# A change to a kernel

A Trainium2 kernel in Tile. Each change is traced through the code before it is run; then its result is given, and at the end why.

## The inputs

From the reference program:

~~~python
D_MODEL = 1024
BATCH = 1
SEQ = 512
DEPTH = 1
PLE_DIM = 256
EPS = 1e-6
NEG_INF = -1e30
N_Q_HEADS = 8
N_KV_HEADS = 2
HEAD_DIM = 64
Q_PER_KV = N_Q_HEADS // N_KV_HEADS
WINDOW = 128
BLOCK = 128
LRU_WIDTH = D_MODEL
LRU_BLOCKS = 8
LRU_BLOCK_DIM = LRU_WIDTH // LRU_BLOCKS
CONV_WIDTH = 4
LRU_C = 8.0
PEER_HEADS = 8
PEER_KEYS = 128
PEER_N_EXPERTS = PEER_KEYS * PEER_KEYS
PEER_QDIM = 256
PEER_HALF = PEER_QDIM // 2
PEER_TOPK = 16
PEER_CHUNK = 128
Q_W = N_Q_HEADS * HEAD_DIM
KV_W = N_KV_HEADS * HEAD_DIM
SPLIT_POINTS = (Q_W, Q_W + KV_W, Q_W + 2 * KV_W, Q_W + 2 * KV_W + LRU_WIDTH,
                Q_W + 2 * KV_W + 2 * LRU_WIDTH, Q_W + 2 * KV_W + 2 * LRU_WIDTH + D_MODEL)
IN_WIDTH = Q_W + 2 * KV_W + 2 * LRU_WIDTH + 2 * D_MODEL
kernel_name = "hybrid_swa_rglru_peer_block"
_drawn_inputs = setup_inputs
def setup_inputs(seed: int = 0) -> dict:
    key = jax.random.key(seed)
    ks = jax.random.split(key, 32)
    L, D = DEPTH, D_MODEL
    nrm = lambda k, shape, s: jax.random.normal(k, shape, jnp.float32) * s
    a0 = jax.random.uniform(ks[10], (L, LRU_WIDTH), jnp.float32, 0.9, 0.999)
    return {
        "x": nrm(ks[0], (BATCH, SEQ, D), 1.0),
        "p": nrm(ks[1], (L, BATCH, SEQ, PLE_DIM), 1.0),
        "norm_mix_g": 1.0 + nrm(ks[2], (L, D), 0.02),
        "w_in": nrm(ks[3], (L, D, IN_WIDTH), D ** -0.5),
        "attn_sink": nrm(ks[4], (L, N_Q_HEADS), 0.5),
        "conv_w": nrm(ks[5], (L, CONV_WIDTH, LRU_WIDTH), CONV_WIDTH ** -0.5),
        "conv_b": nrm(ks[6], (L, LRU_WIDTH), 0.02),
        "lru_wa": nrm(ks[7], (L, LRU_BLOCKS, LRU_BLOCK_DIM, LRU_BLOCK_DIM), LRU_BLOCK_DIM ** -0.5),
        "lru_ba": nrm(ks[8], (L, LRU_WIDTH), 0.02),
        "lru_wx": nrm(ks[9], (L, LRU_BLOCKS, LRU_BLOCK_DIM, LRU_BLOCK_DIM), LRU_BLOCK_DIM ** -0.5),
        "lru_bx": nrm(ks[11], (L, LRU_WIDTH), 0.02),
        "lru_lambda": jnp.log(a0) - jnp.log1p(-a0),
        "w_up_attn": nrm(ks[12], (L, Q_W, D), Q_W ** -0.5),
        "w_up_lru": nrm(ks[13], (L, LRU_WIDTH, D), LRU_WIDTH ** -0.5),
        "w_o": nrm(ks[14], (L, D, D), D ** -0.5),
        "norm_ffn_g": 1.0 + nrm(ks[15], (L, D), 0.02),
        "peer_wq": nrm(ks[16], (L, D, PEER_HEADS * PEER_QDIM), D ** -0.5),
        "peer_k1": nrm(ks[17], (L, PEER_KEYS, PEER_HALF), PEER_HALF ** -0.5),
        "peer_k2": nrm(ks[18], (L, PEER_KEYS, PEER_HALF), PEER_HALF ** -0.5),
        "peer_u": nrm(ks[19], (L, PEER_N_EXPERTS, D), D ** -0.5),
        "peer_v": nrm(ks[20], (L, PEER_N_EXPERTS, D), PEER_HEADS ** -0.5),
        "norm_ple_g": 1.0 + nrm(ks[21], (L, D), 0.02),
        "ple_w_gate": nrm(ks[22], (L, D, D), D ** -0.5),
        "ple_w_proj": nrm(ks[23], (L, PLE_DIM, D), PLE_DIM ** -0.5),
        "final_g": 1.0 + nrm(ks[24], (D,), 0.02),
    }
def setup_inputs(seed=0):
    import zlib
    import numpy as np
    out = dict(_drawn_inputs(seed))
    spreads = {}
    factors = {'norm_mix_g': 3.489,
     'attn_sink': 29.846,
     'lru_ba': 8.0,
     'lru_bx': 8.0,
     'norm_ple_g': 64.0,
     'final_g': 8.143,
     'conv_b': 3.363,
     'norm_ffn_g': 8.0}
    for name, (base, spread) in spreads.items():
        noise = np.random.default_rng([zlib.crc32(name.encode()), seed]).standard_normal(out[name].shape)
        drawn = base * np.exp(spread * noise) if base else spread * noise
        out[name] = __import__('jax').numpy.asarray(drawn.astype(out[name].dtype))
    for name, factor in factors.items():
        out[name] = (out[name] * factor).astype(out[name].dtype)
    return out
~~~

## The kernel

This version passes the check below. Parts that the changes do not touch are left out, as marked.

~~~python
import math
from contextlib import ExitStack
import concourse.bass as bass
import concourse.tile as tile
from concourse import mybir
# ... lines 6 to 11 stand in the diff
OP = mybir.AluOpType
AX = mybir.AxisListType
S, D = 512, 1024
NT = S // 128
KD = D // 128
EPS = 1e-6
NEG = -1e30
# ... lines 19 to 28 stand in the diff
IB = 4
@with_exitstack
def trunk_kernel(ctx: ExitStack, tc: tile.TileContext, x, xT, pT, small, sinkb, rows, w_in, w_ua, w_ul,
                 w_ab, w_o, w_q, k12, uT, vP, uN, w_pg, w_pp, out):
    nc = tc.nc
    G = ctx.enter_context(tc.tile_pool(name="glob", bufs=1))
    wsx = ExitStack()
    WS = wsx.enter_context(tc.tile_pool(name="wstream", bufs=2))
    DR = ctx.enter_context(tc.tile_pool(name="dram", bufs=1, space=bass.MemoryType.DRAM))
    PSUM = bass.MemoryType.PSUM
    ps_pool = [None]
    def bank(tag, bufs):
        return ps_pool[0].tile([128, 512], F32, name="b" + tag, tag=tag, bufs=bufs)
    def split(pool, src, n, tag, lo_eng=None, bufs=2):
        hi = pool.tile([128, n], F32R, name=tag + "h", tag=tag + "h", bufs=bufs)
        lo = pool.tile([128, n], F32R, name=tag + "l", tag=tag + "l", bufs=bufs)
        nc.scalar.activation(hi, src, AF.Copy)
        (lo_eng or nc.gpsimd).tensor_tensor(lo, src, hi.bitcast(F32), OP.subtract)
        return hi, lo
    def wload(src, lo_eng=None):
        raw = WS.tile([128, 1024], F32, name="wr", tag="wr", bufs=NWR)
        nc.sync.dma_start(raw, src)
        return split(WS, raw, 1024, "w", lo_eng)
    def mm3(ps, lh, ll, rh, rl, first, last):
        nc.tensor.matmul(ps, lh, rh, start=first, stop=False)
        nc.tensor.matmul(ps, lh, rl, start=False, stop=False)
        nc.tensor.matmul(ps, ll, rh, start=False, stop=last)
    sm = G.tile([128, 72], F32, name="sm")
    nc.scalar.dma_start(sm, small)
# ... lines 58 to 65 left out
    nc.vector.tensor_scalar(ident, iota, part, None, op0=OP.is_equal)
    def row_of(j):
        return bass.AP(tensor=rows.tensor, offset=rows.offset + j * D, ap=[[0, 128], [1, D]])
    def rstd_of(pool, srcs, tag, junks, parts=False):
# ... lines 70 to 73 left out
        if parts:
# ... lines 75 to 77 left out
            nc.vector.tensor_tensor(ssq, sq[0], sq[1], OP.add)
# ... lines 79 to 81 left out
        nc.vector.tensor_scalar(ms, ssq, 1.0 / D, EPS, op0=OP.mult, op1=OP.add)
        nc.vector.tensor_scalar(y, ms.bitcast(I32), 1, None, op0=OP.logical_shift_right)
        nc.vector.tensor_scalar(y, y, -1.0, float(0x5F3759DF), op0=OP.mult, op1=OP.add)
        yf = y.bitcast(F32)
        for c in (-3.0, -12.0, -768.0):
# ... lines 87 to 91 left out
            nc.vector.scalar_tensor_tensor(yf, t, c, yf, op0=OP.add, op1=OP.mult)
        nc.vector.tensor_scalar(o, yf, -1.0 / 8192, None, op0=OP.mult)
        return o
    def norm_tile(pool, src, row, xn, hi, lo, tag, pst):
        r = rstd_of(pool, [src], tag, [xn])
        nc.vector.scalar_tensor_tensor(xn, src, r, row, op0=OP.mult, op1=OP.mult)
        transposed(xn, hi, lo, pst)
    def transposed(xn, hi, lo, pst):
        for q in range(2):
            ps = bank(*pst)
# ... lines 102 to 104 left out
            o = slice(4 * q, 4 * q + 4)
            nc.scalar.activation(hi[:, o], pv, AF.Copy)
            nc.vector.tensor_tensor(lo[:, o], pv, hi[:, o].bitcast(F32), OP.subtract)
    wdram = DR.tile([128, TD // GRP, 128 * GRP], F32, name="wdram")
    hdram = DR.tile([NT, 128, D], F32, name="hdram")
    ppdram = DR.tile([NT, 128, D], F32, name="ppdram")
    gdram = DR.tile([KD, 2, 128, S], F32, name="gdram")
    pre = ExitStack()
    X = pre.enter_context(tc.tile_pool(name="xn", bufs=1))
    xh = X.tile([128, KD, S], F32R, name="xh")
    xl = X.tile([128, KD, S], F32R, name="xl")
    ath = X.tile([128, 4, S], F32R, name="ath")
    atl = X.tile([128, 4, S], F32R, name="atl")
    rech = X.tile([128, KD, S], F32R, name="rech")
    recl = X.tile([128, KD, S], F32R, name="recl")
    psa = pre.enter_context(tc.tile_pool(name="psa", bufs=1, space=PSUM))
    ps_pool[0] = psa
    PJ, AT, RI = ("pj", 3), ("at", 3), ("ri", 2)
    F_AT = {0: 6, 1: 3, 2: 3, 3: 3, 4: 1}
    plan = [("kqv", c) for c in range(6)]
    fill = [(c, j) for c in range(KD) for j in range(2)]
    for r in range(NT + 1):
        x0, x1, o0, o1 = 2 * r, 2 * r + 1, 2 * r - 2, 2 * r - 1
        n = F_AT[r]
        here = [("fill",) + fill.pop(0) for _ in range(n)]
# ... lines 130 to 166 left out
    def proj(ps):
        wh, wl = w_next()
# ... lines 169 to 171 left out
    with tc.tile_pool(name="xin", bufs=1) as XI:
# ... lines 173 to 196 left out
    with tc.tile_pool(name="att", bufs=1) as A, tc.tile_pool(name="lru", bufs=1) as L:
# ... lines 198 to 219 left out
        first = [bank(*PJ), bank(*PJ)]
# ... lines 221 to 235 left out
        ps = bank(*PJ)
# ... lines 237 to 239 left out
        ps = bank(*AT)
        for t in range(NT):
            ts = slice(t * 128, (t + 1) * 128)
# ... lines 243 to 269 left out
        def a_exp(n, i):
            _, kw, _, _ = kspan(n)
# ... lines 272 to 281 left out
        def a_pt(n, i):
            jp, g = divmod(i, 2)
            kb0, _, _, _ = kspan(n)
# ... lines 285 to 294 left out
        def a_out(n):
            kb0, _, tq, _ = kspan(n)
            pth, ptl = pts.pop(n)
            for g in range(2):
                po = bank(*AT)
# ... lines 300 to 340 left out
        def l_split(n):
            wr = L.tile([128, 256], F32, name="abr", tag="abr", bufs=2)
            nc.sync.dma_start(wr, w_ab[n])
            cs[n] = split(L, wr, 256, "ab", nc.vector) + split(L, xc[n], S, "c", nc.vector)
        def l_gates(n):
            wh, wl, ch, cl = cs.pop(n)
# ... lines 347 to 366 left out
        def l_scan(n):
# ... lines 368 to 370 left out
            nc.vector.tensor_tensor_scan(th, a, i, 0.0, OP.mult, OP.add)
        def l_gproj(n):
            pgs_[n] = bank(*PJ)
            proj(pgs_[n])
        def l_gelu(n):
            a, i, th = gt.pop(n)
            nc.scalar.activation(a, pgs_.pop(n), AF.Gelu_apprx_tanh)
            nc.vector.tensor_tensor(th, th, a, OP.mult)
            hsc[n] = th
        def l_rec(n):
            hs = hsc.pop(n)
            nc.scalar.activation(rech[:, n, :], hs, AF.Copy)
            nc.vector.tensor_tensor(recl[:, n, :], hs, rech[:, n, :].bitcast(F32), OP.subtract)
        def f_proj(c, j):
            ps = bank(*PJ)
            proj(ps)
            g = L.tile([128, S], F32, name="gf", tag="gf", bufs=2)
            nc.scalar.activation(g, ps, AF.Copy)
            nc.scalar.dma_start(gdram[c, j], g)
        run = {"l_proj": l_proj, "l_gproj": l_gproj, "fill": f_proj, "a_score": a_score, "a_exp": a_exp, "a_pt": a_pt,
               "a_out": a_out, "l_conv": l_conv, "l_split": l_split, "l_exp": l_exp, "l_scan": l_scan,
               "l_gelu": l_gelu, "l_rec": l_rec, "l_gates": l_gates}
        with tc.manual_schedule(engines={mybir.EngineType.Activation, mybir.EngineType.PE}):
            for op in plan[6:]:
                run[op[0]](*op[1:])
    R = ExitStack()
    M = R.enter_context(tc.tile_pool(name="mrg", bufs=1, side="right"))
    mh = M.tile([128, KD, S], F32R, name="mh")
    ml = M.tile([128, KD, S], F32R, name="ml")
# ... lines 400 to 402 left out
    with tc.tile_pool(name="mrgt", bufs=1) as MT:
        for c in range(KD):
            gt_ = MT.tile([128, 2, S], F32, name="gt", tag="gt", bufs=2)
            nc.sync.dma_start(gt_, gdram[c].rearrange("j p s -> p j s"))
            nc.scalar.activation(gt_, gt_, AF.Sigmoid)
            gs = [gt_[:, 0], gt_[:, 1]]
            raw = MT.tile([128, 512], F32, name="uar", tag="uar", bufs=2)
            nc.sync.dma_start(raw, w_ua[c])
            wh, wl = split(MT, raw, 512, "ua", nc.vector, bufs=1)
            pa = bank(*RI)
            for k in range(4):
                w = slice(k * 128, (k + 1) * 128)
                mm3(pa, wh[:, w], wl[:, w], ath[:, k, :], atl[:, k, :], k == 0, k == 3)
            wh, wl = w_next()
            pl = bank(*AT)
            for k in range(KD):
                w = slice(k * 128, (k + 1) * 128)
                mm3(pl, wh[:, w], wl[:, w], rech[:, k, :], recl[:, k, :], k == 0, k == KD - 1)
            nc.vector.tensor_tensor(gs[0], pa, gs[0], OP.mult)
            nc.vector.tensor_tensor(gs[1], pl, gs[1], OP.mult)
            nc.vector.tensor_tensor(gs[0], gs[0], gs[1], OP.add)
            nc.scalar.activation(mh[:, c, :], gs[0], AF.Copy)
            nc.vector.tensor_tensor(ml[:, c, :], gs[0], mh[:, c, :].bitcast(F32), OP.subtract)
    for t in range(NT):
        nc.scalar.dma_start(h_t[t], x[t * 128:(t + 1) * 128, :])
    pre.close()
    ctx_u = ExitStack()
    psu = ctx_u.enter_context(tc.tile_pool(name="psu", bufs=1, space=PSUM))
    psb = ExitStack()
    ps_pool[0] = psb.enter_context(tc.tile_pool(name="psb", bufs=1, space=PSUM))
    GB, HB = ("g", 4), ("h", 2)
    pos = [bank(*GB) for _ in range(NT)]
    for kp in range(4):
        wh, wl = wload(w_o[0, kp], nc.vector if kp % 2 else None)
        for kk in range(2):
            k = 2 * kp + kk
            w = slice(kk * 512, (kk + 1) * 512)
            for t in range(NT):
                ts = slice(t * 128, (t + 1) * 128)
                mm3(pos[t], mh[:, k, ts], ml[:, k, ts], wh[:, w], wl[:, w], k == 0, k == KD - 1)
    for t in range(NT):
        o = h_t[t][:, 0:512]
        nc.vector.tensor_tensor(o, pos[t], o, OP.add)
    for kp in range(4):
        raw = WS.tile([128, 1024], F32, name="wr", tag="wr", bufs=NWR)
        nc.sync.dma_start(raw, w_o[1, kp])
        rv = raw.rearrange("p (k c) -> p k c", k=2)
        o = slice(2 * kp, 2 * kp + 2)
        nc.scalar.activation(woh[:, o], rv, AF.Copy)
        nc.vector.tensor_tensor(wol[:, o], rv, woh[:, o].bitcast(F32), OP.subtract)
    DN = ExitStack()
    Q = DN.enter_context(tc.tile_pool(name="xn2", bufs=1))
    x2h = Q.tile([128, KD, S], F32R, name="x2h")
    x2l = Q.tile([128, KD, S], F32R, name="x2l")
    x2t = Q.tile([128, D], F32, name="x2t")
    with tc.tile_pool(name="nrm2", bufs=1) as T:
        row = T.tile([128, D], F32, name="row")
        nc.sync.dma_start(row, row_of(1))
        pr = T.tile([128, 2 * S], F32, name="pr")
        nc.scalar.dma_start(pr, pT)
        ph, pl = split(T, pr, 2 * S, "p", nc.vector, bufs=1)
        wpr = T.tile([128, 2 * D], F32, name="wpr")
        nc.scalar.dma_start(wpr, w_pp)
        wph, wpl = split(T, wpr, 2 * D, "wp", nc.vector, bufs=1)
        for t in range(NT):
            ts = slice(t * 128, (t + 1) * 128)
            ps = bank(*GB)
            for k in range(KD):
                mm3(ps, mh[:, k, ts], ml[:, k, ts], woh[:, k, :], wol[:, k, :], k == 0, k == KD - 1)
            o = h_t[t][:, 512:]
            nc.vector.tensor_tensor(o, ps, o, OP.add)
            nc.sync.dma_start(hdram[t], h_t[t])
            xn = x2t if t < NTG else T.tile([128, D], F32, name="hn", tag="hn", bufs=2)
            norm_tile(T, h_t[t], row, xn, x2h[:, :, ts], x2l[:, :, ts], "b", HB)
        for t in range(NT):
            for q in range(2):
                pp = bank(*GB)
                for k in range(2):
                    a = slice(k * S + t * 128, k * S + t * 128 + 128)
                    w = slice(k * D + q * 512, k * D + q * 512 + 512)
                    mm3(pp, ph[:, a], pl[:, a], wph[:, w], wpl[:, w], k == 0, k == 1)
                po = T.tile([128, 512], F32, name="po", tag="po", bufs=2)
                nc.scalar.activation(po, pp, AF.Copy)
                nc.sync.dma_start(ppdram[t, :, q * 512:(q + 1) * 512], po)
    R.close()
    actp = ctx.enter_context(tc.tile_pool(name="actp", bufs=1, side="right"))
    ug = actp.tile([128, 128], I32, name="ug")
    vg = actp.tile([128, 128], I32, name="vg")
# ... lines 491 to 498 stand in the diff
        for k in range(KD):
            c = slice(k * 128, (k + 1) * 128)
            mm3(ps, wh[:, c], wl[:, c], x2h[:, k, NTG * 128:], x2l[:, k, NTG * 128:], k == 0, k == KD - 1)
        u_gelu(e, ps)
    def u_gelu(e, ps):
        if AHEAD <= e < AHEAD + EXTRA:
            a = actx.tile([128, TD], F32, name="actx", tag="actx", bufs=EXTRA)
        else:
            a = actp.tile([128, TD], F32, name="act", tag="act", bufs=AHEAD)
        nc.scalar.activation(a, ps, AF.Gelu_apprx_tanh)
        acts[e] = a
    with tc.tile_pool(name="topk", bufs=1, side="right") as T:
        vals = T.tile([128, NT, 16, 16], F32, name="vals")
# ... lines 512 to 579 stand in the diff
                        c, w = L["cand"][:, h, :], L["cand2"][:, h, :]
                        nc.vector.max(top[t][:, h, 0:8], c)
                        nc.vector.max_index(posu[t][:, h, 0:8], top[t][:, h, 0:8], c)
                        nc.vector.match_replace(w, top[t][:, h, 0:8], c, -3.0e38)
# ... lines 584 to 641 stand in the diff
                    nc.vector.tensor_copy(vg, f)
                    return
# ... lines 644 to 656 stand in the diff
            t, q = NTG + n // 32, n % 32
            kind = PAT[n % len(PAT)]
            tr, trn = trs[t], trns[t]
            am = ams[n] = T2.tile([128, 4, 128], F32, name="am", tag="am" + kind, bufs=3 if kind == "P" else 2)
            for j, c in enumerate(range(4 * q, 4 * q + 4)):
                if kind == "A":
                    nc.scalar.activation(am[:, j, :], iota, AF.Abs, bias=trn[:, 0, c:c + 1])
                    nc.scalar.activation(am[:, j, :], am[:, j, :], AF.Relu, scale=trn[:, 1, c:c + 1],
                                         bias=tr[:, 2, c:c + 1])
                else:
                    (nc.vector if kind == "D" else nc.gpsimd).tensor_scalar(
                        am[:, j, :], iota, tr[:, 0, c:c + 1], tr[:, 2, c:c + 1], op0=OP.is_equal, op1=OP.mult)
        def b_make(n):
            t, q = NTG + n // 32, n % 32
            bm = bms[n] = T2.tile([128, 4, 128], F32, name="bm", tag="bm", bufs=4)
            nc.vector.tensor_tensor(bm, iota[:, None, :].to_broadcast([128, 4, 128]),
                                    trs[t][:, 1, 4 * q:4 * q + 4, None].to_broadcast([128, 4, 128]), OP.is_equal)
        def w_make(n):
            am, bm = ams.pop(n), bms.pop(n)
            pw = bank(*GB)
            for j in range(4):
                nc.tensor.matmul(pw[:, j * 128:(j + 1) * 128], am[:, j, :], bm[:, j, :], start=True, stop=True)
            tk = 4 * n
            if tk % GRP == 0:
                wst[0] = T2.tile([128, 128, GRP], F32, name="wst", tag="wst", bufs=2)
            o = tk % GRP
            nc.scalar.activation(wst[0][:, :, o:o + 4], pw.rearrange("p (t i) -> p i t", t=4), AF.Copy)
            if o + 4 == GRP:
                parts = [(0, IB), (IB, 128)] if n == NGRP - 1 else [(0, 128)]
# ... lines 686 to 724 stand in the diff
                for m in range(n, min(n + 7, NGRP)):
                    if m // 32 <= limit and m not in begun and m - n <= lead[PAT[m % len(PAT)]]:
                        begun.add(m)
                        a_make(m)
            nb = 0
            for n in range(NGRP):
                q, k = n % 32, n // 32
                have = k + (not later[k] and k + 1 < NTD)
                start(n, have)
# ... lines 734 to 743 stand in the diff
    psb.close()
    psy = ctx_u.enter_context(tc.tile_pool(name="psy", bufs=1, space=PSUM, reuse_waits="tile"))
    E = ctx.enter_context(tc.tile_pool(name="dense", bufs=1, side="right", reuse_waits="tile"))
    NG = 4
    def row_tile(name, tag, bufs):
        return E.tile([128, D], F32, name=name, tag=tag, bufs=bufs)
    vflat = vP.rearrange("a b d -> (a b) d")
    fetched = {}
    def g_fetch(j):
        src, idx, k = (uN, ug, j) if j < 128 else (vflat, vg, j - 128)
        b = row_tile("gb", "gb", NG)
        nc.gpsimd.indirect_dma_start(out=b, out_offset=None, in_=src,
                                     in_offset=bass.IndirectOffsetOnAxis(ap=idx[:, k:k + 1], axis=0))
        fetched[j] = b
    def g_use(j):
        b = fetched.pop(j)
        k = j % 128
        if j < 128:
            nc.vector.scalar_tensor_tensor(scr, b, 1.0, x2t, op0=OP.mult, op1=OP.mult, accum_out=dots[:, k:k + 1])
            if k == 127:
                nc.scalar.activation(cg, dots, AF.Gelu_apprx_tanh)
                nc.vector.tensor_tensor(cg, cg, gg, OP.mult)
        elif k == 0:
            nc.vector.tensor_scalar(yg, b, cg[:, 0:1], None, op0=OP.mult)
        else:
            nc.vector.scalar_tensor_tensor(yg, b, cg[:, k:k + 1], yg, op0=OP.mult, op1=OP.add)
    ys = [[psy.tile([128, 512], F32, name="y", tag="y", bufs=6) for _ in range(2)] for _ in range(NTD)]
    vs, vrs, hs, wts = {}, {}, {}, {}
    def wt_load(i):
        w = E.tile([128, TD // GRP, IB, GRP], F32, name="wt", tag="wt", bufs=2)
        nc.sync.dma_start(w.rearrange("p g i t -> p g (i t)"), wdram[:, :, i * IB * GRP:(i + 1) * IB * GRP])
        wts[i] = w
# ... lines 776 to 779 left out
    def v_split(e):
        vr = vrs.pop(e)
        vs[e] = split(E, vr, D, "v", nc.vector if e + AHEAD < 128 or e % 2 else nc.gpsimd)
    def h_make(e):
        a = acts.pop(e)
        hf = E.tile([128, TD], F32, name="hf", tag="hf", bufs=2)
        nc.vector.tensor_tensor(hf.rearrange("p (g t) -> p g t", t=GRP), a.rearrange("p (g t) -> p g t", t=GRP),
                                wts[e // IB][:, :, e % IB, :], OP.mult)
        hs[e] = split(E, hf, TD, "hx", nc.vector)
    def v_mm(e, t):
        (hh_, hl_), (vh, vl) = hs[e], vs[e]
        ts = slice(t * 128, (t + 1) * 128)
        for q in range(2):
            d = slice(q * 512, (q + 1) * 512)
            mm3(ys[t][q], hh_[:, ts], hl_[:, ts], vh[:, d], vl[:, d], e == 0, e == 127)
    def pw_load(c):
        raw = PW.tile([128, 1024], F32, name="wgr", tag="wgr", bufs=2)
        nc.sync.dma_start(raw, w_pg[c])
        nc.scalar.activation(wgh[:, c, :], raw, AF.Copy)
        nc.vector.tensor_tensor(wgl[:, c, :], raw, wgh[:, c, :].bitcast(F32), OP.subtract)
    def rate(e):
        return min(256, int(2.6 * (e + 1) - 1.4 * max(0, e + AHEAD - 127) - 1.3 * min(EXTRA, e + 1)))
    hs2, pjs, x3s, pgs = {}, {}, {}, {}
    def p_load(t):
        hs2[t] = row_tile("hh", "gb", NG)
        nc.sync.dma_start(hs2[t], hdram[t])
    def p_norm(t):
        h = hs2[t]
        if t < NTG:
            nc.vector.tensor_tensor(h, yg, h, OP.add)
        else:
            for q in range(2):
                d = slice(q * 512, (q + 1) * 512)
                nc.vector.tensor_tensor(h[:, d], ys[t - NTG][q], h[:, d], OP.add)
# ... lines 814 to 817 left out
    def p_trans(t):
        hn, hi, lo = x3s[t]
        transposed(hn, hi, lo, ("u", 2))
    def p_gate(t):
        _, hi, lo = x3s[t]
        pjs[t] = row_tile("pj", "vr", 4)
        nc.gpsimd.dma_start(pjs[t], ppdram[t])
        for q in range(2):
            d = slice(q * 512, (q + 1) * 512)
            pg = psy.tile([128, 512], F32, name="pg", tag="y", bufs=6)
            for k in range(KD):
                mm3(pg, hi[:, k, :], lo[:, k, :], wgh[:, k, d], wgl[:, k, d], k == 0, k == KD - 1)
            pgs[t, q] = pg
    def p_out(t):
        h = hs2[t]
        o = row_tile("o", "scr", 1)
        halves = [slice(q * 512, (q + 1) * 512) for q in range(2)]
        for q, d in enumerate(halves):
            sg = E.tile([128, 512], F32, name="sg2", tag="sg2", bufs=2)
            nc.scalar.activation(sg, pgs[t, q], AF.Sigmoid)
            nc.vector.tensor_tensor(sg, pjs[t][:, d], sg, OP.mult)
            nc.vector.tensor_tensor(h[:, d], h[:, d], sg, OP.add)
        r = rstd_of(E, [h[:, d] for d in halves], "d", [o[:, d] for d in halves], parts=True)
        for q, d in enumerate(halves):
            nc.vector.scalar_tensor_tensor(o[:, d], h[:, d], r, fgb[:, d], op0=OP.mult, op1=OP.mult)
            (nc.scalar if q else nc.sync).dma_start(out[t * 128:(t + 1) * 128, d], o[:, d])
    def v_tail():
        a, b, c = range(NTG, NT)
# ... lines 846 to 853 left out
        p_norm(b)
        p_trans(a)
        p_out(0)
        p_gate(a)
        p_norm(c)
        p_trans(b)
        p_out(a)
        p_gate(b)
        p_trans(c)
        p_out(b)
        p_gate(c)
        p_out(c)
# ... lines 866 to 875 stand in the diff
        cg = E.tile([128, 128], F32, name="cg")
        g0 = g1 = 0
        for e in range(128):
            if e % IB == 0 and e + IB < 128:
                wt_load(e // IB + 1)
            if e + 1 < 128:
                v_load(e + 2)
                v_split(e + 1)
                h_make(e + 1)
            if EXTRA <= e + 1 and e + AHEAD + 1 < 128:
                u_load(e + AHEAD + 1)
            if EXTRA <= e and e + AHEAD < 128:
                u_tile(e + AHEAD)
            if e + AHEAD == 127:
                DN.close()
                wsx.close()
                PW = ctx.enter_context(tc.tile_pool(name="plew", bufs=1))
                wgh = PW.tile([128, 8, 1024], F32R, name="wgh")
                wgl = PW.tile([128, 8, 1024], F32R, name="wgl")
                row = PW.tile([128, D], F32, name="row")
                fgb = PW.tile([128, D], F32, name="fgb")
            if e + AHEAD > 127 and (e + AHEAD) % 3 == 0 and (e + AHEAD - 128) // 3 < 8:
                pw_load((e + AHEAD - 128) // 3)
            for j in range(g0, rate(e)):
                g_fetch(j)
            for j in range(g1, g0):
                g_use(j)
            g1, g0 = g0, rate(e)
            if e == 119:
                nc.sync.dma_start(row, row_of(2))
                nc.sync.dma_start(fgb, row_of(3))
            if e == 120:
                for t in range(NT):
                    p_load(t)
            if e == 123:
                p_norm(0)
            if e < 126:
                for t in range(NTD):
                    v_mm(e, t)
        v_tail()
    ctx_u.close()
def _layout(inp):
# ... lines 918 to 920 left out
    def cols(v):
        return v.reshape(8, 128).T
# ... lines 923 to 927 left out
    o["xT"] = c(a["x"][0].T.reshape(KD, 128, S).transpose(1, 0, 2)).reshape(128, KD * S)
    o["pT"] = c(a["p"][0, 0].T.reshape(2, 128, S).transpose(1, 0, 2)).reshape(128, 2 * S)
    conv_w = a["conv_w"][0].T.reshape(8, 128, 4).transpose(1, 0, 2).reshape(128, 32)
    o["small"] = c(np.concatenate([cols(a[n][0]) for n in ("conv_b", "lru_ba", "lru_bx", "lru_lambda")] + [conv_w, cols(a["norm_mix_g"][0])],
# ... lines 932 to 942 left out
    o["w_q"] = ctiles(a["peer_wq"][0])
    o["k12"] = c(np.concatenate([a["peer_k1"][0].T, a["peer_k2"][0].T], axis=1))
    u = a["peer_u"][0]
    o["uT"] = c(u.reshape(128, 128, 8, 128).transpose(1, 3, 2, 0)).reshape(128, 128, 1024)
# ... lines 947 to 951 left out
def kernel(**inputs):
# ... lines 953 to 961 left out
    out = nc.dram_tensor("out_0_dram", (S, D), F32, kind="ExternalOutput").ap()
# ... lines 963 to 965 left out
    return r.results[0]["out_0_dram"].reshape(1, S, D)
~~~

## The check

Each version is built for the chip and then run in the instruction-level simulator with its race detector on. The run must end, and the outputs must be finite and agree with the reference within bounds. A version can fail by a data race, a semaphore race, a deadlock, NaN or inf, wrong values, a read of memory that it has not written, or a refusal by the build. The simulator fills memory that was never written with NaN and refuses most reads of bytes that still belong to an earlier tile. Tile gives a tile its slot at its first write; tiles of one tag take their slots in the order in which the code first writes them, while other ready work may be reordered; a deadlock over slots is found when the kernel is built. The race detector takes semaphore waits and drains, with what follows from them, as order. Queue order serves between TensorE's matmuls and transposes, except in the row-tile case below; on another engine it does not order a compute instruction's write after an earlier compute instruction's read, whatever the distance. It also counts as data races, when nothing orders them, two engines on one PSUM bank and 32-partition quadrant, reads included; two matmuls from different row tiles of one tiling mode into one bank and quadrant; and two Pool instructions in which different Q7 cores both read or both write the same 16 partitions, the cores being counted from each operand's start partition. A wait on an engine's compute instruction covers its earlier compute instructions. Most reads of SBUF or PSUM bytes last written under another tensor's name are refused, padding included.

## Change 1, to the kernel above

~~~diff
--- before.py
+++ after.py
@@ -6,6 +6,7 @@
 from concourse._compat import with_exitstack
 F32 = mybir.dt.float32
 F32R = mybir.dt.float32r
+BF16 = mybir.dt.bfloat16
 I32 = mybir.dt.int32
 U32 = mybir.dt.uint32
 AF = mybir.ActivationFunctionType
@@ -19,10 +20,10 @@
 NTG = 1
 NTD = NT - NTG
 TD = NTD * 128
-PAT = "DPPADPDP"
-EXTRA = 5
-AHEAD = 24
-F0, F1 = 5, 3
+PAT = "DPADPDAP"
+EXTRA = 3
+AHEAD = 20
+N4, F0 = 20, 4
 NCAND = 80
 NWR = 3
 GRP = 32
@@ -491,8 +492,15 @@
     gg = actp.tile([128, 128], F32, name="gg")
     actx = DN.enter_context(tc.tile_pool(name="actx", bufs=1))
     acts, us = {}, {}
+    uraw = {}
+    def u_raw(e):
+        uraw[e] = WS.tile([128, 1024], F32, name="wr", tag="wr", bufs=NWR)
+        nc.sync.dma_start(uraw[e], uT[e])
+    def u_split(e):
+        us[e] = split(WS, uraw.pop(e), 1024, "w", nc.vector)
     def u_load(e):
-        us[e] = wload(uT[e], nc.vector)
+        u_raw(e)
+        u_split(e)
     def u_tile(e):
         wh, wl = us.pop(e)
         ps = psu.tile([128, 512], F32, name="u", tag="u", bufs=2)[:, :TD]
@@ -512,68 +520,34 @@
         idxu = T.tile([128, NT, 16, 16], U32, name="idxu")
         x2f = T.tile([128, KD, TD], F32, name="x2f")
         order = list(range(NTG, NT)) + list(range(NTG))
-        tx = ExitStack()
-        T1 = tx.enter_context(tc.tile_pool(name="topk1", bufs=1, side="right"))
-        kr = T1.tile([128, 256], F32, name="kr")
-        nc.sync.dma_start(kr, k12)
-        k_h, k_l = split(T1, kr, 256, "k12", bufs=1)
-        for hh in range(16):
-            wh, wl = wload(w_q[hh])
-            ps = bank(*GB)
-            for k in range(KD):
-                c = slice(k * 128, (k + 1) * 128)
-                mm3(ps, wh[:, c], wl[:, c], x2h[:, k, :], x2l[:, k, :], k == 0, k == KD - 1)
-            qh2 = T1.tile([128, S], F32R, name="qh2", tag="qh2", bufs=2)
-            ql2 = T1.tile([128, S], F32R, name="ql2", tag="ql2", bufs=2)
-            nc.scalar.activation(qh2, ps, AF.Copy)
-            nc.vector.tensor_tensor(ql2, ps, qh2.bitcast(F32), OP.subtract)
-            pk = bank(*HB)
-            kk = slice((hh % 2) * 128, (hh % 2) * 128 + 128)
-            for t in order:
-                ts = slice(t * 128, (t + 1) * 128)
-                mm3(pk[:, ts], qh2[:, ts], ql2[:, ts], k_h[:, kk], k_l[:, kk], True, True)
-            sc = T1.tile([128, S], F32, name="sc", tag="sc", bufs=2)
-            nc.scalar.activation(sc, pk, AF.Copy)
-            for t in order:
-                s = sc[:, t * 128:(t + 1) * 128]
-                v, ix = vals[:, t, hh, :], idxu[:, t, hh, :]
-                w = T1.tile([128, 128], F32, name="mr", tag="mr", bufs=4)
-                nc.vector.max(v[:, 0:8], s)
-                nc.vector.max_index(ix[:, 0:8], v[:, 0:8], s)
-                nc.vector.match_replace(w, v[:, 0:8], s, -3.0e38)
-                nc.vector.max(v[:, 8:16], w)
-                nc.vector.max_index(ix[:, 8:16], v[:, 8:16], w)
-            if 4 <= hh < 4 + KD:
-                k = hh - 4
-                nc.vector.tensor_tensor(x2f[:, k], x2h[:, k, NTG * 128:].bitcast(F32),
-                                        x2l[:, k, NTG * 128:].bitcast(F32), OP.add)
-        tx.close()
-        tx = ExitStack()
-        T2 = tx.enter_context(tc.tile_pool(name="topk2", bufs=1, side="right", reuse_waits="tile"))
-        wst, top, posu, gs, trs, trns = {}, {}, {}, {}, {}, {}
+        top, posu, gs, trs, trns = {}, {}, {}, {}, {}
         def small(name, dt=F32):
-            return T2.tile([128, 128], dt, name=name, tag=name, bufs=1)
-        def topk2(t):
+            return T.tile([128, 128], dt, name=name, tag=name, bufs=1)
+        def topk2(t, cuts=((0, 8),)):
             steps = []
             do = steps.append
             L = {}
-            def begin():
-                L["idf"] = T2.tile([128, 16, 16], F32, name="idf", tag="idf", bufs=1)
-                nc.vector.tensor_copy(L["idf"], idxu[:, t])
-                L["ii"] = L["idf"].rearrange("p (h z) k -> p h z k", z=2)
-                vv = vals[:, t].rearrange("p (h z) k -> p h z k", z=2)
-                cand = L["cand"] = T2.tile([128, 8, NCAND], F32, name="cand", tag="cand", bufs=1)
-                L["cand2"] = T2.tile([128, 8, NCAND], F32, name="cand2", tag="cand2", bufs=1)
-                nc.vector.tensor_tensor(cand[:, :, 0:16], vv[:, :, 1, :], vv[:, :, 0, 0:1].to_broadcast([128, 8, 16]),
-                                        OP.add)
-                for a in range(1, 8):
-                    nc.vector.tensor_tensor(cand[:, :, 8 + 8 * a:16 + 8 * a], vv[:, :, 1, 0:8],
-                                            vv[:, :, 0, a:a + 1].to_broadcast([128, 8, 8]), OP.add)
-                nc.vector.tensor_tensor(cand[:, :, 72:80], vv[:, :, 0, 8:16],
-                                        vv[:, :, 1, 0:1].to_broadcast([128, 8, 8]), OP.add)
-                top[t] = T2.tile([128, 8, 16], F32, name="top", tag="top", bufs=1)
-                posu[t] = T2.tile([128, 8, 16], U32, name="posu", tag="posu", bufs=1)
-            do(begin)
+            def begin(lo, hi):
+                def run():
+                    if lo == 0:
+                        L["idf"] = T.tile([128, 16, 16], BF16, name="idf", tag="idf", bufs=1)
+                        L["ii"] = L["idf"].rearrange("p (h z) k -> p h z k", z=2)
+                        L["cand"] = T.tile([128, 8, NCAND], F32, name="cand", tag="cand", bufs=1)
+                        L["cand2"] = T.tile([128, 8, NCAND], F32, name="cand2", tag="cand2", bufs=1)
+                        top[t] = T.tile([128, 8, 16], F32, name="top", tag="top", bufs=1)
+                        posu[t] = T.tile([128, 8, 16], U32, name="posu", tag="posu", bufs=1)
+                    hs, n = slice(lo, hi), hi - lo
+                    nc.vector.tensor_copy(L["idf"][:, 2 * lo:2 * hi], idxu[:, t, 2 * lo:2 * hi])
+                    vv = vals[:, t].rearrange("p (h z) k -> p h z k", z=2)
+                    cand = L["cand"]
+                    nc.vector.tensor_tensor(cand[:, hs, 0:16], vv[:, hs, 1, :],
+                                            vv[:, hs, 0, 0:1].to_broadcast([128, n, 16]), OP.add)
+                    nc.vector.tensor_tensor(cand[:, hs, 16:72].rearrange("p h (a b) -> p h a b", b=8),
+                                            vv[:, hs, 1, None, 0:8].to_broadcast([128, n, 7, 8]),
+                                            vv[:, hs, 0, 1:8, None].to_broadcast([128, n, 7, 8]), OP.add)
+                    nc.vector.tensor_tensor(cand[:, hs, 72:80], vv[:, hs, 0, 8:16],
+                                            vv[:, hs, 1, 0:1].to_broadcast([128, n, 8]), OP.add)
+                return run
             def heads(h0):
                 def run():
                     for h in (h0, h0 + 1):
@@ -584,58 +558,54 @@
                         nc.vector.max(top[t][:, h, 8:16], w)
                         nc.vector.max_index(posu[t][:, h, 8:16], top[t][:, h, 8:16], w)
                 return run
-            for h0 in range(0, 8, 2):
-                do(heads(h0))
             def soft0():
-                g = gg if t < NTG else T2.tile([128, 128], F32, name="g", tag="g", bufs=2)
+                g = gg if t < NTG else T.tile([128, 128], F32, name="g", tag="g", bufs=2)
                 gs[t] = g
                 g3 = g.rearrange("p (h k) -> p h k", h=8)
                 nc.vector.tensor_tensor(g3, top[t], top[t][:, :, 0:1].to_broadcast([128, 8, 16]), OP.subtract)
                 nc.scalar.activation(g, g, AF.Exp)
-            do(soft0)
-            def place():
-                q8u = small("q8u", U32)
-                po = posu[t].rearrange("p h k -> p (h k)")
-                nc.vector.tensor_scalar(q8u, po, 3, None, op0=OP.logical_shift_right)
-                pf, q8, ov, aa, bb = small("pf"), small("q8"), small("ov"), small("aa"), small("bb")
-                nc.vector.tensor_copy(pf, po)
-                nc.vector.tensor_copy(q8, q8u)
-                nc.vector.tensor_scalar(ov, pf, 72.0, 0.0, op0=OP.subtract, op1=OP.max)
-                nc.vector.tensor_scalar(aa, q8, 1.0, 0.0, op0=OP.subtract, op1=OP.max)
-                nc.vector.tensor_tensor(aa, aa, ov, OP.add)
-                nc.vector.scalar_tensor_tensor(bb, q8, -8.0, pf, op0=OP.mult, op1=OP.add)
-                nc.vector.tensor_scalar(q8, q8, 1.0, 8.0, op0=OP.is_equal, op1=OP.mult)
-                nc.vector.tensor_tensor(bb, bb, q8, OP.add)
-                nc.vector.tensor_tensor(bb, bb, ov, OP.subtract)
-                L["ab"] = aa, bb
-            do(place)
+            def place(lo, hi):
+                def run():
+                    if lo == 0:
+                        L["w"] = small("q8u", U32), [small(n_) for n_ in ("pf", "q8", "ov", "aa", "bb")]
+                        L["ab"] = L["w"][1][3:]
+                    o = slice(16 * lo, 16 * hi)
+                    po = posu[t].rearrange("p h k -> p (h k)")[:, o]
+                    q8u, (pf, q8, ov, aa, bb) = L["w"][0][:, o], [x_[:, o] for x_ in L["w"][1]]
+                    nc.vector.tensor_scalar(q8u, po, 3, None, op0=OP.logical_shift_right)
+                    nc.vector.tensor_copy(pf, po)
+                    nc.vector.tensor_copy(q8, q8u)
+                    nc.vector.tensor_scalar(ov, pf, 72.0, 0.0, op0=OP.subtract, op1=OP.max)
+                    nc.vector.tensor_scalar(aa, q8, 1.0, 0.0, op0=OP.subtract, op1=OP.max)
+                    nc.vector.tensor_tensor(aa, aa, ov, OP.add)
+                    nc.vector.scalar_tensor_tensor(bb, q8, -8.0, pf, op0=OP.mult, op1=OP.add)
+                    nc.vector.tensor_scalar(q8, q8, 1.0, 8.0, op0=OP.is_equal, op1=OP.mult)
+                    nc.vector.tensor_tensor(bb, bb, q8, OP.add)
+                    nc.vector.tensor_tensor(bb, bb, ov, OP.subtract)
+                return run
             def soft1():
                 g = gs[t]
                 g3 = g.rearrange("p (h k) -> p h k", h=8)
-                sg = T2.tile([128, 8], F32, name="sgs", tag="sgs", bufs=2)
+                sg = T.tile([128, 8], F32, name="sgs", tag="sgs", bufs=2)
                 nc.vector.tensor_reduce(sg, g3, AX.X, OP.add)
                 nc.vector.reciprocal(sg, sg)
                 nc.vector.tensor_tensor(g3, g3, sg[:, :, None].to_broadcast([128, 8, 16]), OP.mult)
-            do(soft1)
             def pick(z, part):
                 def run():
                     if part == 0:
-                        L["i", z] = T2.tile([128, 128], F32, name=f"i{z}", tag=f"i{z}", bufs=1)
+                        L["i", z] = T.tile([128, 128], F32, name=f"i{z}", tag=f"i{z}", bufs=1)
                     hs = slice(4 * part, 4 * part + 4)
-                    eq = T2.tile([128, 4, 16, 16], F32, name="eq", tag="eq", bufs=1)
+                    eq = T.tile([128, 4, 16, 16], BF16, name="eq", tag="eq", bufs=1)
                     ab3 = L["ab"][z].rearrange("p (h k) -> p h k", h=8)[:, hs]
                     nc.vector.tensor_tensor(eq, iota[:, None, None, 0:16].to_broadcast([128, 4, 16, 16]),
                                             ab3[:, :, :, None].to_broadcast([128, 4, 16, 16]), OP.is_equal)
                     nc.vector.tensor_tensor(eq, eq, L["ii"][:, hs, z, None, :].to_broadcast([128, 4, 16, 16]), OP.mult)
                     nc.vector.tensor_reduce(L["i", z].rearrange("p (h k) -> p h k", h=8)[:, hs], eq, AX.X, OP.add)
                 return run
-            for z in range(2):
-                for part_ in range(2):
-                    do(pick(z, part_))
             def end():
                 i0, i1 = L["i", 0], L["i", 1]
                 if t < NTG:
-                    f = T2.tile([128, 128], F32, name="fi", tag="fi", bufs=1)
+                    f = T.tile([128, 128], F32, name="fi", tag="fi", bufs=1)
                     nc.vector.scalar_tensor_tensor(f, i0, 128.0, i1, op0=OP.mult, op1=OP.add)
                     nc.vector.tensor_copy(ug, f)
                     nc.vector.scalar_tensor_tensor(f, i1, 128.0, i0, op0=OP.mult, op1=OP.add)
@@ -644,13 +614,131 @@
                 ps = bank(*HB)
                 for j, src in enumerate((i0, i1, gs[t])):
                     nc.tensor.transpose(ps[:, j * 128:(j + 1) * 128], src, ident)
-                tr = trs[t] = T2.tile([128, 3, 128], F32, name="tr", tag="tr", bufs=2)
+                tr = trs[t] = T.tile([128, 3, 128], F32, name="tr", tag="tr", bufs=2)
                 pv = ps[:, 0:384].rearrange("p (j t) -> p j t", j=3)
                 nc.scalar.activation(tr, pv, AF.Copy)
-                trn = trns[t] = T2.tile([128, 2, 128], F32, name="trn", tag="trn", bufs=2)
+                trn = trns[t] = T.tile([128, 2, 128], F32, name="trn", tag="trn", bufs=2)
                 nc.scalar.activation(trn, pv[:, 0:3:2], AF.Copy, scale=-1.0)
+            for lo, hi in cuts:
+                do(begin(lo, hi))
+                for h0 in range(lo, hi, 2):
+                    do(heads(h0))
+                if hi == 8:
+                    do(soft0)
+                do(place(lo, hi))
+                for part_ in range(lo // 4, hi // 4):
+                    do(pick(0, part_))
+                    do(pick(1, part_))
+            do(soft1)
             do(end)
             return steps
+        NF = N4
+        raws, filled, loaded, fps = {}, [0], [0], {}
+        def f_load():
+            if loaded[0] < NF:
+                tag = ("wr", "wr", "wr", "wh", "wl")[loaded[0] % 5]
+                if tag == "wr":
+                    raw = WS.tile([128, 1024], F32, name=tag, tag=tag, bufs=NWR)
+                else:
+                    raw = WS.tile([128, 1024], F32R, name=tag, tag=tag, bufs=2).bitcast(F32)
+                raws[loaded[0]] = raw
+                nc.sync.dma_start(raw, uT[loaded[0]])
+                loaded[0] += 1
+        def fill(upto):
+            while filled[0] < min(upto, NF * KD):
+                e, k = divmod(filled[0], KD)
+                if k == 0:
+                    fps[0] = psu.tile([128, 512], F32, name="u", tag="u", bufs=2)[:, :TD]
+                nc.tensor.matmul(fps[0], raws[e][:, k * 128:(k + 1) * 128], x2f[:, k, :], start=k == 0,
+                                 stop=k == KD - 1)
+                if k == KD - 1:
+                    raws.pop(e)
+                    f_load()
+                    u_gelu(e, fps[0])
+                filled[0] += 1
+        tx = ExitStack()
+        T1 = tx.enter_context(tc.tile_pool(name="topk1", bufs=1, side="right"))
+        first = topk2(NTG, ((0, 4), (4, 8)))
+        for hh in range(KD):
+            nc.vector.tensor_tensor(x2f[:, hh], x2h[:, hh, NTG * 128:].bitcast(F32),
+                                    x2l[:, hh, NTG * 128:].bitcast(F32), OP.add)
+        with tc.manual_schedule():
+            kr = T1.tile([128, 256], F32, name="kr")
+            nc.sync.dma_start(kr, k12)
+            k_h, k_l = split(T1, kr, 256, "k12", lo_eng=nc.vector, bufs=1)
+            wraw, ws, qs, scs = {}, {}, {}, {}
+            def q_load(hh):
+                if hh < 16:
+                    wraw[hh] = WS.tile([128, 1024], F32, name="wr", tag="wr", bufs=NWR)
+                    nc.sync.dma_start(wraw[hh], w_q[hh])
+            def q_split(hh):
+                if hh < 16:
+                    ws[hh] = split(WS, wraw.pop(hh), 1024, "w")
+            def q_proj(hh):
+                wh, wl = ws.pop(hh)
+                ps = bank(*GB)
+                for k in range(KD):
+                    c = slice(k * 128, (k + 1) * 128)
+                    mm3(ps, wh[:, c], wl[:, c], x2h[:, k, :], x2l[:, k, :], k == 0, k == KD - 1)
+                qh2 = T1.tile([128, S], F32R, name="qh2", tag="qh2", bufs=2)
+                ql2 = T1.tile([128, S], F32R, name="ql2", tag="ql2", bufs=2)
+                nc.scalar.activation(qh2, ps, AF.Copy)
+                nc.vector.tensor_tensor(ql2, ps, qh2.bitcast(F32), OP.subtract)
+                qs[hh] = qh2, ql2
+            def q_keys(hh):
+                qh2, ql2 = qs.pop(hh)
+                pk = bank(*HB)
+                kk = slice((hh % 2) * 128, (hh % 2) * 128 + 128)
+                for t in order:
+                    ts = slice(t * 128, (t + 1) * 128)
+                    mm3(pk[:, ts], qh2[:, ts], ql2[:, ts], k_h[:, kk], k_l[:, kk], True, True)
+                scs[hh] = T.tile([128, S], F32, name="sc", tag="sc", bufs=4)
+                nc.scalar.activation(scs[hh], pk, AF.Copy)
+            def topk1(hh, t):
+                def run():
+                    s = scs[hh][:, t * 128:(t + 1) * 128]
+                    v, ix = vals[:, t, hh, :], idxu[:, t, hh, :]
+                    w = T.tile([128, 128], F32, name="mr", tag="mr", bufs=4)
+                    nc.vector.max(v[:, 0:8], s)
+                    nc.vector.max_index(ix[:, 0:8], v[:, 0:8], s)
+                    nc.vector.match_replace(w, v[:, 0:8], s, -3.0e38)
+                    nc.vector.max(v[:, 8:16], w)
+                    nc.vector.max_index(ix[:, 8:16], v[:, 8:16], w)
+                return run
+            rest = []
+            q_load(0)
+            q_load(1)
+            q_split(0)
+            for hh in range(16):
+                q_load(hh + 2)
+                q_split(hh + 1)
+                room = 6.4
+                if hh >= 2:
+                    topk1(hh - 2, NTG)()
+                    room -= 1.4
+                    rest += [(hh - 2, topk1(hh - 2, t)) for t in order[1:]]
+                if hh >= 10 and len(first) > 9:
+                    first.pop(0)()
+                    room -= 2.5
+                while rest and (room > 0 or rest[0][0] <= hh - 5):
+                    rest.pop(0)[1]()
+                    room -= 1.4
+                q_proj(hh)
+                if hh:
+                    q_keys(hh - 1)
+            for _ in range(2):
+                f_load()
+            fill(4)
+            q_keys(15)
+            topk1(14, NTG)()
+            while len(first) > 9:
+                first.pop(0)()
+            topk1(15, NTG)()
+            rest += [(hh, topk1(hh, t)) for hh in (14, 15) for t in order[1:]]
+        tx.close()
+        tx = ExitStack()
+        T2 = tx.enter_context(tc.tile_pool(name="topk2", bufs=1, side="right", reuse_waits="tile"))
+        wst = {}
         NGRP = NTD * 32
         ams, bms = {}, {}
         def a_make(n):
@@ -686,39 +774,15 @@
                 for i0, i1 in parts:
                     nc.sync.dma_start(wdram[:, tk // GRP, i0 * GRP:i1 * GRP],
                                       wst[0][:, i0:i1].rearrange("p i t -> p (i t)"))
-        NF = AHEAD + EXTRA
-        raws, filled, loaded, fps = {}, [0], [0], {}
-        def f_load():
-            if loaded[0] < NF:
-                tag = ("wr", "wr", "wr", "wh", "wl")[loaded[0] % 5]
-                if tag == "wr":
-                    raw = WS.tile([128, 1024], F32, name=tag, tag=tag, bufs=NWR)
-                else:
-                    raw = WS.tile([128, 1024], F32R, name=tag, tag=tag, bufs=2).bitcast(F32)
-                raws[loaded[0]] = raw
-                nc.sync.dma_start(raw, uT[loaded[0]])
-                loaded[0] += 1
-        def fill(upto):
-            while filled[0] < min(upto, NF * KD):
-                e, k = divmod(filled[0], KD)
-                if k == 0:
-                    fps[0] = psu.tile([128, 512], F32, name="u", tag="u", bufs=2)[:, :TD]
-                nc.tensor.matmul(fps[0], raws[e][:, k * 128:(k + 1) * 128], x2f[:, k, :], start=k == 0,
-                                 stop=k == KD - 1)
-                if k == KD - 1:
-                    raws.pop(e)
-                    f_load()
-                    u_gelu(e, fps[0])
-                filled[0] += 1
         with tc.manual_schedule():
-            for _ in range(NWR + 2):
+            for _ in range(NWR):
                 f_load()
-            steps = topk2(NTG)
-            for step in steps[:-1]:
+            for k, step in enumerate(first):
+                fill((F0 * KD * (k + 1)) // len(first))
                 step()
-            fill(F0 * KD)
-            steps[-1]()
             later = [topk2(NTG + 1), topk2(NTG + 2), [s_ for t in range(NTG) for s_ in topk2(t)]]
+            later[0] = [f_ for _, f_ in rest] + later[0]
+            size = [len(x_) for x_ in later]
             lead = {"P": 6, "A": 3, "D": 2}
             begun = set()
             def start(n, limit):
@@ -734,10 +798,15 @@
                 while nb <= min(n + 2, NGRP - 1) and nb // 32 <= have:
                     b_make(nb)
                     nb += 1
-                if q % 2 == 0 and later[k] and (k < 2 or q >= 2):
+                while later[k] and len(later[k]) * 24 > size[k] * (23 - q):
                     later[k].pop(0)()
+                if n == NGRP - 12:
+                    u_raw(NF)
+                    u_raw(NF + 1)
+                if n == NGRP - 4:
+                    u_split(NF)
                 w_make(n)
-                fill(F0 * KD + (n + 1) * (NF - F0 - F1) * KD // NGRP)
+                fill(F0 * KD + (n + 1) * (NF - F0) * KD // NGRP)
             assert not any(later)
             fill(NF * KD)
         tx.close()
@@ -866,10 +935,16 @@
     ps_pool[0] = psu
     with tc.manual_schedule():
         v_load(0)
+        wt_load(0)
         v_load(1)
-        wt_load(0)
+        u_split(N4 + 1)
+        u_tile(N4)
         v_split(0)
+        u_raw(N4 + 2)
+        u_split(N4 + 2)
+        u_tile(N4 + 1)
         h_make(0)
+        u_tile(N4 + 2)
         scr = row_tile("scr", "scr", 1)
         yg = E.tile([128, D], F32, name="yg")
         dots = E.tile([128, 128], F32, name="dots")
~~~

### Trace

1. The hunks in order.
 - Header: `BF16` is added.
 - Constants: `PAT` changes, `EXTRA` 5→3, `AHEAD` 24→20, `N4, F0 = 20, 4`; `F1` goes. These size tags `act` and `actx` and feed the dense loop.
 - `u_load` is split into `u_raw` (tag `wr`, DMA) and `u_split` (tags `wh`, `wl`).
 - The old query loop goes; the `topk2` tiles move from `T2` to `T`; `idf` and `eq` become BF16; `begin` and `place` take head ranges.
 - The fill helpers move up. A manually ordered query loop appears: `wr`, `wh`/`wl`, `qh2`/`ql2`, banks `g` and `h`, `sc` with 4 slots, `mr`.
 - The grid loop gets `rest` merged into `later[0]`, paced pops, and `u_raw(20)`, `u_raw(21)`, `u_split(20)`.
 - Dense prologue: `wt_load(0)` moves up; `u_split(21)`, `u_tile(20)`, `u_raw(22)`, `u_split(22)`, `u_tile(21)`, `u_tile(22)` are added.
 - The dense `for e in range(128)` loop is unchanged, but reads the new `AHEAD` and `EXTRA`.

2. Are BF16 tiles legal and exact? `idf` holds key indices 0..127, exact in bf16; `eq` holds 0/1 and then one index. The sum goes to `L["i", z]`, which is F32, so the accumulating output is not narrow. All are in SBUF, so the 4-byte rule for PSUM writes does not apply. Legal.

3. Does the merged candidate add keep its layout? For a=1..7 the old code wrote columns 8+8a..16+8a, which is 16..72. The new view `(a b)` with b=8 puts row a-1 at 16+8(a-1), the same column. The shapes [128, n, 7, 8] agree. Closed.

4. Does the first half of `first` read scores too early? Its steps are begin, two heads, place, two picks (6), then begin, two heads, soft0, place, two picks (7), then soft1 and end: 15. `len(first) > 9` pops one at each of hh=10..15, six in all. `begin(0,4)` runs at hh=10 and needs entries 0..7; `topk1(hh - 2, NTG)` has reached 8. The second begin is the first of the remaining nine, after `topk1(15, NTG)()`. Ordered.

5. Can the 4 `sc` slots lock? Each hh from 2 adds three items to `rest`. Up to hh=9, room after the first call is 5.0, enough for four pops, so the list is emptied. From hh=10 room is 2.5: two pops, so backlog grows by one a trip, to 6 at hh=15. Those are entries 12 and 13. `q_keys(15)` needs the slot of 11, whose readers have all been issued. Entries 12..15 hold the four slots and their 12 items go to `later[0]`, in `T`, which stays open when T1 closes. No cycle.

6. Do the fill loads collide on `wr`, `wh`, `wl`? Two loads and then three give 0..4: three `wr`, one `wh`, one `wl`. At n=84, fill has reached 32 + 84*128//96 = 144, which is 18 whole experts. Experts 18 and 19 sit in `wh` and `wl`, so `u_raw(20)` and `u_raw(21)` find free `wr` slots. At n=92, 154 matmuls are done, expert 18 included; `u_split(20)` takes the slots of 13 and 14. `u_split(21)` follows `fill(160)` and takes those of 18 and 19. `u_split(22)` reuses the slots of 20, whose reader `u_tile(20)` is already issued. Closed.

7. Do the activations line up? `fill` produces 0..19 in `act` (20 slots), the prologue 20..22 in `actx` (3). In the loop, e=2 meets `EXTRA <= e + 1` and loads 23; e=3 runs `u_tile(23)`, whose slot was that of 0, consumed by `h_make(0)`. The last is e=107, expert 127. The chain is complete.

8. Space on the right side in the grid phase: `sc` adds 4·2048 and `mr` 4·512, 10240 bytes. `idf` saves 512, `eq` 2048, `act` 4·1536=6144, `actx` 2·1536=3072, 11776 together. It shrinks by 1536. T1's own tiles are smaller than T2's two 16 KiB `wst` tiles.

9. `later`: size[0] is 12+13=25; popping while `len*24 > size*(23-q)` empties it by q=23, before `a_make` of the next tile may begin. `later[2]` reads tile 0's entries 14 and 15 only after `later[0]` made them. Ordered.

10. What else in the dense loop depends on `AHEAD`? `DN.close()` moves to e=107. `x2t` is last read by `g_use(127)`; rate reaches 128 at e=50, so that is long past. The gathers reach 256 at e=99, before `p_load` at e=120.

11. The weight loads: `if e + AHEAD > 127 and (e + AHEAD) % 3 == 0 and (e + AHEAD - 128) // 3 < 8: pw_load(...)`. With `AHEAD` 24, e + AHEAD takes 129, 132, ..., 150 (e=105..126), giving c = 0, 1, ..., 7. Is that still so with 20? The largest sum is 127+20 = 147. The hits are e=109 (129, c=0), 112, 115, 118, 121, 124 and 127 (147, 19//3 = 6). c=7 needs 150, which is e=130, outside `range(128)`. So `pw_load(7)` never runs from this loop.

12. Who else writes `wgh[:, 7, :]` and `wgl[:, 7, :]`? In the printed lines only `pw_load` does, and its only printed call is that one. Lines 846 to 853 of `v_tail` are left out; the earlier version already loaded all eight in the loop, so nothing printed calls for another load there. The reader is `p_gate`: `for k in range(KD): mm3(pg, hi[:, k, :], lo[:, k, :], wgh[:, k, d], wgl[:, k, d], ...)`, with k=7 in each group. PW is opened after `DN.close()` and `wsx.close()`, so those bytes are never written under the names `wgh` and `wgl`; they may be old bytes of other tiles or untouched memory.

13. Weighing: the query loop, the slot rotations and the prologue close. The missing eighth chunk is certain on every schedule and is met at the eighth k of the first gate group, before any output depends on it. The forecast is a refused read of bytes not written under the tile's name, rather than finite wrong values. The remaining doubt is the omitted part of `v_tail`.

Verdict before the run: it reads memory that it has not written, or goes out of bounds (chance of passing: 5 in 100).

### Result

The version read memory that it had not written, or went out of bounds.

~~~text
RuntimeError: Attempt to read data for sbuf tensor wgh_14794 (id: 2361) accessed memory that's potentially conflicting with
  - x2h_3035 (line 456, id: 450)
~~~

## Trying a fix

Step 11 found it, with steps 12 and 13: the message's `wgh_14794` is the `wgh` tile whose chunk 7 lacks `pw_load(7)`, and `x2h_3035` is the closed `DN` tile whose bytes it covers. A spacing of 2 fits all eight loads after `e` = 107.

~~~diff
--- before.py
+++ after.py
@@ -970,6 +970,6 @@
                 row = PW.tile([128, D], F32, name="row")
                 fgb = PW.tile([128, D], F32, name="fgb")
-            if e + AHEAD > 127 and (e + AHEAD) % 3 == 0 and (e + AHEAD - 128) // 3 < 8:
-                pw_load((e + AHEAD - 128) // 3)
+            if e + AHEAD > 127 and (e + AHEAD) % 2 == 0 and (e + AHEAD - 128) // 2 < 8:
+                pw_load((e + AHEAD - 128) // 2)
             for j in range(g0, rate(e)):
                 g_fetch(j)
~~~

The loads now fall at `e` = 108, 110, ..., 122 with c = 0 to 7, all after `PW` opens and before `p_gate`. Each `wgr` slot is reused only after readers issued two loads earlier, and no tile is added, so space is unchanged. The closer spacing forms no new cycle. The remaining risk is a fault in the omitted tail lines or a race that the refused read hid. Chance of passing: 88 in 100.

The patched version passed the check.

The run confirms that all eight `wgh` and `wgl` chunks are now written before `p_gate` reads them; the patched version was not run on a chip. This is a cure: the missing weights are really loaded. Every part of the change stays, and only the spacing of three trips between loads is given up. A `pw_load(7)` after the loop, before `v_tail()`, would be another place.

## Why change 1 failed

The deciding rule is the check's: most reads of SBUF or PSUM bytes last written under another tensor's name are refused, and a matmul's read of `wgh` is one of them. Before the change `AHEAD = 24` protected these lines, since the sum reached 150 at `e = 126`, inside `range(128)`.

A chip would be harmed as well (not run): by the code it would take stale bytes as gate weights for the last 128 rows of the contraction, likely giving wrong outputs.

The trace in hindsight. The forecast of the failure was right. Step 11 decided it by running the guard to e = 127, and step 12 tied the gap to `p_gate`. Step 8 is false where it says "Space on the right side" and "It shrinks by 1536". The `actx` pool is entered through `DN` with no `side="right"`, so its 3072 bytes do not count there: the right side gains 10240 and loses 8704, a growth of 1536. Only both sides together shrink by 1536. Step 12 leaned on left-out lines of `v_tail` for the absence of another `pw_load` call. The refused read of `wgh`, and the pass of the patched version with only the guard altered, bear that reading out.

To carry over. When a constant such as `AHEAD` changes, rerun every loop guard that uses it up to the loop's last trip, and compare the set of chunks loaded with the set the reader walks.
